# A change to a kernel

A Trainium2 kernel in raw Bass. Each change is traced through the code before it is run; then its result is given, and at the end why.

## The inputs

From the reference program:

~~~python
D_MODEL = 1024
BATCH = 1
SEQ = 256
DEPTH = 2
GRID_W = 64
CTX_LEN = 256
MLA_HEADS = 8
MLA_NOPE = 64
MLA_ROPE = 32
MLA_V = 64
MLA_Q_LORA = 256
MLA_KV_LORA = 128
MLA_SCALE = (MLA_NOPE + MLA_ROPE) ** -0.5
NA_HEADS = 4
NA_HEAD_DIM = 64
NA_WIN_R = 8
NA_WIN_C = 16
NA_COL_BLOCK = 16
NA_KEY_COLS = 32
NA_SCALE = NA_HEAD_DIM ** -0.5
FT_GROUPS = 4
FT_GROUP_DIM = 64
N_EXPERTS = 16
N_GROUPS = 4
EXPERTS_PER_GROUP = N_EXPERTS // N_GROUPS
TOP_K = 2
EXPERT_FF = 256
ROPE_THETA = 10000.0
NORM_EPS = 1e-6
Q_BLOCK = 128
NEG_INF = -1e30
N_BRANCH = 3
MLA_WIDTH = MLA_HEADS * MLA_V
NA_WIDTH = NA_HEADS * NA_HEAD_DIM
FT_WIDTH = FT_GROUPS * FT_GROUP_DIM
IN_SPLITS = (MLA_Q_LORA, MLA_KV_LORA, MLA_ROPE, NA_WIDTH, NA_WIDTH, NA_WIDTH, FT_WIDTH)
IN_WIDTH = sum(IN_SPLITS)
kernel_name = 'hybrid_mla_natten_fnet_groupmoe_block'
_drawn_inputs = setup_inputs
def setup_inputs(seed: int = 0) -> dict:
    key = jax.random.key(seed)
    ks = jax.random.split(key, 32)
    cnt = [0]
    def nrm(shape, scale):
        k = ks[cnt[0]]
        cnt[0] += 1
        return jax.random.normal(k, shape, jnp.float32) * scale
    D = D_MODEL
    L = DEPTH
    return {
        'x': nrm((BATCH, SEQ, D), 1.0),
        'c': nrm((BATCH, D), 1.0),
        'ctx': nrm((BATCH, CTX_LEN, D), 1.0),
        'c_ctx': nrm((D,), 1.0),
        'w_ada': nrm((L, D, 6 * D), 0.5 * D ** -0.5),
        'b_ada': nrm((L, 6 * D), 0.02),
        'norm1_g': 1.0 + nrm((L, D), 0.05),
        'norm2_g': 1.0 + nrm((L, D), 0.05),
        'w_in': nrm((L, D, IN_WIDTH), D ** -0.5),
        'q_norm_g': 1.0 + nrm((L, MLA_Q_LORA), 0.05),
        'w_q_up': nrm((L, MLA_Q_LORA, MLA_HEADS * (MLA_NOPE + MLA_ROPE)), MLA_Q_LORA ** -0.5),
        'kv_norm_g': 1.0 + nrm((L, MLA_KV_LORA), 0.05),
        'w_kv_up': nrm((L, MLA_KV_LORA, MLA_HEADS * (MLA_NOPE + MLA_V)), MLA_KV_LORA ** -0.5),
        'na_rpb': nrm((L, NA_HEADS, 2 * NA_WIN_R - 1, 2 * NA_WIN_C - 1), 0.1),
        'w_gate': nrm((L, D, N_BRANCH * D), D ** -0.5),
        'b_gate': nrm((L, N_BRANCH * D), 0.02),
        'w_br_mla': nrm((L, MLA_WIDTH, D), MLA_WIDTH ** -0.5),
        'w_br_na': nrm((L, NA_WIDTH, D), NA_WIDTH ** -0.5),
        'w_br_ft': nrm((L, FT_WIDTH, D), FT_WIDTH ** -0.5),
        'w_out': nrm((L, D, D), D ** -0.5),
        'router_w': nrm((D, N_EXPERTS), D ** -0.5),
        'router_bias': nrm((N_EXPERTS,), 0.01),
        'w_e_gate': nrm((L, N_EXPERTS, D, EXPERT_FF), D ** -0.5),
        'w_e_up': nrm((L, N_EXPERTS, D, EXPERT_FF), D ** -0.5),
        'w_e_down': nrm((L, N_EXPERTS, EXPERT_FF, D), EXPERT_FF ** -0.5),
        'final_norm_g': 1.0 + nrm((D,), 0.05),
    }
def setup_inputs(seed=0):
    import zlib
    import numpy as np
    out = dict(_drawn_inputs(seed))
    spreads = {}
    factors = {'q_norm_g': 6.754, 'kv_norm_g': 8.0, 'na_rpb': 8.0, 'b_gate': 5.925}
    for name, (base, spread) in spreads.items():
        noise = np.random.default_rng([zlib.crc32(name.encode()), seed]).standard_normal(out[name].shape)
        drawn = base * np.exp(spread * noise) if base else spread * noise
        out[name] = jnp.asarray(drawn.astype(out[name].dtype))
    for name, factor in factors.items():
        out[name] = (out[name] * factor).astype(out[name].dtype)
    return out
~~~

## The kernel

This version passes the check below. Parts that the changes do not touch are left out, as marked.

~~~python
from contextlib import ExitStack
import concourse.bass as bass
from concourse import mybir
import numpy as np
F32 = mybir.dt.float32
F32R = mybir.dt.float32r
ALU = mybir.AluOpType
ACT = mybir.ActivationFunctionType
AX = mybir.AxisListType.X
P = 128
D = 1024
KB = D // P
S_LAT = 256
S_CTX = 256
T = S_LAT + S_CTX
DEPTH = 2
# ... lines 17 to 22 left out
N_EXP, N_GRP = 16, 4
# ... lines 24 to 29 left out
MOD = 6 * KB
CH = 2048
CW = 256
# ... lines 33 to 36 left out
N_OUT = D // CW
# ... lines 38 to 46 left out
V_RB = V_FN + KB
V_RW = V_RB + N_EXP + 2
V_ALL = V_RW + KB * N_EXP
def build(nc, wts, xin, vecs, rope, dft, biases, out):
    ctx = ExitStack()
    with ctx:
# ... lines 53 to 62 left out
        h_hi = place("h_hi", [P, KB, T], F32R)
        h_lo = place("h_lo", [P, KB, T], F32R)
        xc = nc.alloc_sbuf_tensor_at("xc", [P, KB, T], F32, offset=h_at)
# ... lines 66 to 71 left out
        sq = place("sq", [P, 2, T], F32)
        rinv = place("rinv", [P, T], F32)
        vec = place("vec", [P, V_ALL], F32)
        ident = place("ident", [P, P], F32)
        ones = place("ones", [P, P], F32)
# ... lines 77 to 80 left out
        mod = place("mod", [P, DEPTH, MOD, 2], F32)
# ... lines 82 to 87 left out
        before = place("before", [P, P], F32)
# ... lines 89 to 126 left out
        hx_hi = place("hx_hi", [P, KB, 3 * P], F32R, A0 + 32 * K1)
        hx_lo = place("hx_lo", [P, KB, 3 * P], F32R, A0 + 44 * K1)
        perm = place("perm", [P, 4, 7 * P], F32R, A0 + 56 * K1)
        permT = place("permT", [P, 7, T], F32R, A0 + 56 * K1)
        rt = place("rt", [P, 14, 4, N_EXP], F32, R0)
# ... lines 132 to 135 left out
        sh2 = place("sh2", [P, KB, 4], F32R, R0 + 15 * 256)
        sh4 = place("sh4", [4, D], F32R, A0 + 74 * K1)
# ... lines 138 to 143 left out
        slots = place("slots", [P, 7 * P], F32, A0 + 88 * K1)
        in_slot = place("in_slot", [4, 7 * P], F32R, A0 + 88 * K1)
# ... lines 146 to 154 left out
        slot = place("slot", [P, 4], F32, S0 + 512)
# ... lines 156 to 160 left out
        bank = [ctx.enter_context(nc.psum_tensor(f"bank{i}", [P, 512], F32)) for i in range(8)]
        def sem(name):
            return ctx.enter_context(nc.semaphore(name))
        full = [sem(f"bank_full{i}") for i in range(8)]
        free = [sem(f"bank_free{i}") for i in range(8)]
# ... lines 166 to 178 left out
        xc_done = sem("xc_done")
        z_done = sem("z_done")
        stream_done = sem("stream_done")
# ... lines 182 to 188 stand in the diff
        spread_used = sem("spread_used")
        htok_done = sem("htok_done")
# ... lines 191 to 194 left out
        nsq_done = sem("nsq_done")
        acc_done = sem("acc_done")
        sum_done = sem("sum_done")
# ... lines 198 to 220 left out
        sc_done = sem("sc_done")
        gmask_done = sem("gmask_done")
        slot_done = sem("slot_done")
        perm_done = sem("perm_done")
# ... lines 225 to 241 left out
        def results(n, banks=None, chunk=False):
            got = []
            for i in range(n):
                b = banks[i] if banks else turn[0] % 8
                if not banks:
                    turn[0] += 1
                got.append((b, held[b]))
                if chunk:
                    of_chunk[b].append(held[b])
                held[b] += 1
            return got
        def nth(b, was):
            return was + 1 - sum(n < was for n in of_chunk[b])
# ... lines 255 to 270 left out
        for l in range(DEPTH):
# ... lines 272 to 296 left out
            for j in range(N_MERGE):
                gate, lead = results(6, chunk=True), results(2, chunk=True)
# ... lines 299 to 314 stand in the diff
            s["hdT"] = [results(1, [2 + i % 2])[0] for i in range(n_it)]
            s["Y"] = [results(2, [4, 5], chunk=True) for u in range(4 + n_ext)]
            s["gx"] = [results(1, [6 + i % 2])[0] for i in range(KB)]
            s["back"] = [results(1, [6 + i % 2])[0] for i in range(2 * KB)]
# ... lines 319 to 339 left out
        for l in range(DEPTH):
            n_it = plan[l]["n_it"]
# ... lines 342 to 371 left out
        def acc_from(n):
            return 5 * n + 2 if n else 0
# ... lines 374 to 393 left out
        def _(sp):
            sp.dma_start(vec[:], vecs).then_inc(vec_in, 16)
# ... lines 396 to 424 left out
        def _(pool):
            nc.gpsimd.memset(ident[:], 0.0).then_inc(consts, 1)
            nc.gpsimd.memset(ones[:], 1.0).then_inc(consts, 1)
# ... lines 428 to 467 left out
        def _(act):
# ... lines 469 to 480 left out
            def chunk_done(s):
                act.wait_ge(w_used, 2 * s + 2)
# ... lines 483 to 515 left out
            def copies(l, nt):
                n0 = l * KB
                for kb in range(KB):
# ... lines 519 to 528 left out
                    for st in range(nt // S_LAT):
                        c = slice(st * S_LAT, (st + 1) * S_LAT)
                        ins = nc.scalar.activation(h_hi[:, kb, c], tmp[:, kb % 2, c], ACT.Identity,
                                                   bias=mod[:, l, kb, st:st + 1])
                    ins.then_inc(hhi_done, 1)
            def token_block(l, kb, nt):
                b, was = plan[l]["tok"][kb]
                act.wait_ge(full[b], nth(b, was))
                nc.scalar.copy(xtok[:, 0:nt, kb * P:(kb + 1) * P], bank[b][:, 0:nt * P].rearrange("p (t k) -> p t k", k=P))\
                  .then_inc(free[b], 1)
# ... lines 539 to 550 left out
            for l in range(DEPTH):
# ... lines 552 to 580 left out
                def lat_high(i):
                    n = nq if i < 2 else T
                    act.wait_ge(latn_done, 3 * l + i + 1)
                    nc.scalar.copy(lat_hi[:, i, 0:n], lat[:, i, 0:n]).then_inc(lathi_done, 1)
# ... lines 585 to 590 left out
                for i, (b, was) in enumerate(L["nak"]):
                    nc.scalar.copy(nak[:, i, :], bank[b][:]).then_inc(free[b], 1)
                high(s0 + 6)
                chunk_done(s0 + 5)
                for i in range(0, nq // P, 2):
                    b, was = L["navu"][i]
                    nc.scalar.copy(u[:, i, :], bank[b][:, CW:2 * CW]).then_inc(ua_done, 1)
                high(s0 + 7)
                for i in (0, 2):
                    b, was = L["navu"][i]
                    nc.scalar.copy(nav[:, i, :], bank[b][:, 0:CW]).then_inc(free[b], 1)
                def spectrum(g):
                    b, was = L["ftp"][g]
                    act.wait_ge(full[b], nth(b, was))
                    nc.scalar.copy(fpq[g % 2][:], bank[b][:]).then_inc(free[b], 1)
                def fourier_high(g):
                    b, was = L["fto"][g]
                    act.wait_ge(full[b], nth(b, was))
                    t0 = (g // 2) * S_LAT
                    nc.scalar.copy(o_sp[:, 6 + g % 2, 0, t0:t0 + S_LAT], bank[b][:, 0:S_LAT]).then_inc(ohi_done, 1)
                def keys(i):
                    b, was = L["kup"][i]
                    act.wait_ge(full[b], nth(b, was))
                    nc.scalar.copy(k[0:64, 2 * i, :], bank[b][0:64, :])
                    nc.scalar.copy(k[0:64, 2 * i + 1, :], bank[b][64:128, :]).then_inc(free[b], 1)
# ... lines 616 to 625 left out
                for i in (0, 2):
                    b, was = L["vup"][i]
                    act.wait_ge(full[b], nth(b, was))
                    nc.scalar.copy(v[:, i, :], bank[b][:]).then_inc(free[b], 1)
# ... lines 630 to 632 left out
                def softmax(i):
                    kind, h, q0, k0, nk = its[i]
                    scale = MLA_SCALE if kind == "mla" else NA_SCALE
                    if i >= 2:
                        b, was = L["PT"][i - 2][-1]
                        act.wait_ge(full[b], nth(b, was))
                    for qb in range(2):
                        b, was = L["S"][i][qb]
                        act.wait_ge(max_done, 2 * (n0 + i) + qb + 1)
                        nc.scalar.activation(prob[:, i % 2, qb, 0:nk * P], bank[b][:, 0:nk * P], ACT.Exp,
                                             bias=smx[:, i % 2, 2 + qb:3 + qb], scale=scale,
# ... lines 644 to 646 left out
                def turned(i):
                    b, was = L["PT"][i][0]
                    act.wait_ge(full[b], nth(b, was))
# ... lines 650 to 655 left out
                def out_high(i):
# ... lines 657 to 660 left out
                    act.wait_ge(full[b], nth(b, was))
                    ob = h // 2 + (0 if kind == "mla" else 4)
                    nc.scalar.copy(o_sp[:, ob, 0, q0:q0 + S_LAT], bank[b][:, 0:S_LAT]).then_inc(ohi_done, 1)
# ... lines 664 to 678 left out
                for j in range(N_MERGE):
                    M = L["merge"][j]
                    for a in range(3):
# ... lines 682 to 684 left out
                        for c in range(2):
# ... lines 686 to 689 left out
                            nc.scalar.activation(g3[:, a, c, 0:nq], bank[b][:, 0:nq], ACT.Sigmoid,
                                                 bias=vec[:, col:col + 1]).then_inc(free[b], 1)
                    for c in range(2):
                        half_high(2 * s + 4 + c)
                        act.wait_ge(m_done, 2 * (N_MERGE * l + j) + c + 1)
# ... lines 695 to 701 stand in the diff
                    half_high(2 * s + 4)
# ... lines 703 to 712 stand in the diff
                block_squares(L["out"][N_OUT - 1], (KB - 2, KB - 1), nq)
                act.wait_ge(sum_done, n_norm[0])
# ... lines 715 to 724 stand in the diff
                    nc.scalar.activation(htok_hi[:, t, :], xtok[:, t, :], ACT.Identity, scale=rs[:, t:t + 1])\
# ... lines 726 to 741 stand in the diff
                    if g + N_HI < N_HALF:
                        half_high(g + N_HI)
                def silu(i):
                    b, was = L["gu"][i]
                    chunk_done(up_chunk(l, i) + 1)
                    nc.scalar.activation(s_act[:, i % 2, :], bank[b][:, 0:FF], ACT.Silu).then_inc(silu_done, 1)
                def hidden_high(i):
                    b, was = L["hdT"][i]
                    act.wait_ge(full[b], nth(b, was))
                    nc.scalar.copy(hdT_hi[:, i % 2, :], bank[b][:, 0:FF]).then_inc(hdhi_done, 1)
                def rows_high(u):
                    chunk_done(down_chunk(l, 4 * u + 3))
                    to = y_hi[:, u, :] if u < 4 else yx_hi[:, u - 4, :]
                    for c in range(2):
                        b, was = L["Y"][u][c]
                        nc.scalar.copy(to[:, c * 512:(c + 1) * 512], bank[b][:]).then_inc(yhi_done, 1)
                for i in range(n_it + 1):
                    hs = step_halves(l, i)
                    if i == 1:
# ... lines 761 to 770 stand in the diff
                        more(hs[1])
                        preload(ACT.Sqrt)
                        rows_high(3 + n_ext)
# ... lines 774 to 787 left out
        def _(dve):
            n_link = [0]
            def link(ins):
                n_link[0] += 1
                ins.then_inc(chain, 1)
                dve.wait_ge(chain, n_link[0])
            def half_low(g):
# ... lines 795 to 797 left out
                nc.vector.tensor_tensor(lo[:, ring_slot[c], o:o + HALF], raw[:, ring_slot[c], o:o + HALF],
                                        w_hi[:, g % N_HI, :].bitcast(F32), ALU.subtract).then_inc(lo_done, 1)
# ... lines 800 to 802 left out
            def chunk_done(s):
                dve.wait_ge(w_used, 2 * s + 2)
            def gather_square(n, kb, nt):
                dve.wait_ge(nsq_done, KB * n + kb + 1)
                if kb > 1:
                    dve.wait_ge(acc_done, acc_from(n) + kb - 1)
                nc.vector.tensor_tensor(rinv[:, 0:nt], sq[:, 0, 0:nt] if kb == 1 else rinv[:, 0:nt], sq[:, kb % 2, 0:nt],
                                        ALU.add).then_inc(acc_done, 1)
# ... lines 811 to 883 left out
            nc.vector.tensor_tensor(pick[:], pick[:], ident[:, 96:98], ALU.add).then_inc(pick_done, 1)
            nc.vector.tensor_copy(of_stream[:, 2:7:2], ones[:, 0:3])
            nc.vector.tensor_scalar(of_stream[:, 3:6:2], ones[:, 0:2], 0.0, None, ALU.mult).then_inc(stream_done, 1)
# ... lines 887 to 889 left out
            for l in range(DEPTH):
# ... lines 891 to 949 left out
                def fourier_low(g):
                    b, was = L["fto"][g]
                    dve.wait_ge(ohi_done, o0 + g + 1)
                    t0 = (g // 2) * S_LAT
# ... lines 954 to 974 left out
                dve.wait_ge(full[b], nth(b, was))
# ... lines 976 to 982 left out
                def maxima(i):
# ... lines 984 to 987 left out
                    for qb in range(2):
                        b, was = L["S"][i][qb]
                        dve.wait_ge(full[b], nth(b, was))
# ... lines 991 to 1001 left out
                def turned(i):
# ... lines 1003 to 1008 left out
                    dve.wait_ge(full[b], nth(b, was))
# ... lines 1010 to 1045 left out
                for j in range(N_MERGE):
# ... lines 1047 to 1073 left out
                    dve.wait_ge(full[b], nth(b, was))
# ... lines 1075 to 1077 left out
                    chunk_done(s)
                    gated(1, 1)
                    gated(2, 1)
                    merged(1)
                    merged_low(0)
# ... lines 1083 to 1091 stand in the diff
                        mod[:, l, 24:32, st:st + 1].to_broadcast([P, KB, N_EXP]), ALU.mult))
                nc.vector.tensor_reduce(shift[:], shw[:].rearrange("p s k e -> p s e k"), AX, ALU.add).then_inc(shw_done, 1)
                n_norm = 2 * l + 1
                for j in range(N_OUT):
                    if 1 <= j:
                        for kb in (2 * j - 2, 2 * j - 1):
                            if kb > 0:
# ... lines 1099 to 1129 stand in the diff
                def H(i, a, n):
                    return rt[:, i, 0:nt, a:a + n]
# ... lines 1132 to 1146 left out
                nc.vector.tensor_tensor(by_stream, by_stream, shift[:, 0:ns, :].rearrange("p s (o e) -> p s o e", o=1)
                                        .to_broadcast([P, ns, nt // ns, N_EXP]), ALU.add).then_inc(z_done, 1)
                dve.wait_ge(sc_done, l + 1)
# ... lines 1150 to 1155 left out
                def beaten(o, v):
# ... lines 1157 to 1160 left out
                    tt(wins[:, 0:nt, :, 4:8], wins[:, 0:nt, :, 4:8],
                       lower_of[:].rearrange("p (o i) j -> p o i j", o=1).to_broadcast([P, nt, 4, 4]), ALU.mult)
                    total(o, wins[:, 0:nt])
                dve.wait_ge(tables, 8)
                beaten(H(6, 4, 4), H(6, 0, 4))
# ... lines 1166 to 1171 stand in the diff
                    total(H(10, a, 4), R(8 + a // 4).rearrange("p t (g e) -> p t e g", e=PER_GRP))
# ... lines 1173 to 1179 stand in the diff
                   lower_of[:].rearrange("p h (g o) -> p h g o", o=1).to_broadcast([P, 4, 4, n_ext]), ALU.mult)
                total(ahead[:], over4[:, :, :, 0:n_ext].rearrange("p h g i -> p h (g i)"))
                link(nc.vector.scalar_tensor_tensor(out=past[:], in0=ahead[:], scalar=float(P), in1=past_of[:],
                                                    op0=ALU.mult, op1=ALU.add))
                link(nc.vector.scalar_tensor_tensor(out=H(12, 0, 4), in0=rank, scalar=P - 0.5, in1=over_t(past[:]),
                                                    op0=ALU.is_ge, op1=ALU.mult))
                tt(H(12, 0, 4), H(12, 0, 4), over_t(first_of[:]), ALU.add)
                nc.vector.tensor_tensor(H(12, 0, 4), H(12, 0, 4), rank, ALU.add).then_inc(free[b], 1)
                dve.wait_ge(free[b], was + 1)
                tt(H(12, 0, 4), H(12, 0, 4), gm, ALU.mult)
                nc.vector.tensor_reduce(slot[:, 0:nt], H(12, 0, 4), AX, ALU.add).then_inc(slot_done, 1)
                dve.wait_ge(slot_done, l + 1)
# ... lines 1192 to 1198 stand in the diff
                    dve.wait_ge(htok_done, t0 + t + 1)
                    nc.vector.scalar_tensor_tensor(out=htok_lo[:, t, :], in0=xtok[:, t, :], scalar=rs[:, t:t + 1],
# ... lines 1201 to 1211 stand in the diff
                link(nc.vector.scalar_tensor_tensor(out=H(11, 0, 4), in0=H(10, 8, 4), scalar=1.5, in1=H(10, 4, 4),
                                                    op0=ALU.is_le, op1=ALU.mult))
                total(H(11, 4, 1), H(11, 0, 4))
                link(nc.vector.reciprocal(H(11, 5, 1), H(11, 4, 1)))
# ... lines 1216 to 1233 left out
                nc.vector.tensor_copy(gxi[:, 0:n_ext], gxf[:, 0:n_ext]).then_inc(gx_done, 1)
                gathered_low(7)
                n_unit = 4 + n_ext
                def unit_gates():
                    b, was = L["gsl"][0]
                    dve.wait_ge(full[b], nth(b, was))
# ... lines 1240 to 1255 left out
                def hidden_low(i):
                    b, was = L["hdT"][i]
                    dve.wait_ge(hdhi_done, i0 + i + 1)
                    nc.vector.tensor_tensor(hdT_lo[:, i % 2, :], bank[b][:, 0:FF], hdT_hi[:, i % 2, :].bitcast(F32),
                                            ALU.subtract).then_inc(free[b], 1)
                def rows_low(u):
                    hi, to = (y_hi[:, u, :], y_lo[:, u, :]) if u < 4 else (yx_hi[:, u - 4, :], yx_lo[:, u - 4, :])
# ... lines 1263 to 1268 left out
                def onto_x(m, b, was):
                    dve.wait_ge(full[b], nth(b, was))
# ... lines 1271 to 1276 left out
                for i in range(n_it + 1):
                    hs = step_halves(l, i)
                    if i == 1:
# ... lines 1280 to 1288 stand in the diff
                        hidden_low(i - 1)
                        more(hs[0])
                        more(hs[1])
                        rows_low(3 + n_ext)
# ... lines 1293 to 1305 left out
                    if 3 <= i < 3 + n_unit:
                        nc.vector.tensor_scalar(permT[:, i - 3, 0:nq], sbr[:, 0:nq], slot_of[:, i - 3:i - 2], None,
                                                ALU.is_equal).then_inc(permT_done, 1)
# ... lines 1309 to 1324 left out
        def _(pe):
            n_sq = [0]
            def claim(res):
                b, was = res
                if was:
                    pe.wait_ge(free[b], was)
# ... lines 1331 to 1345 left out
            def norm_sum(res, n, nt):
                b, was = res[0]
                claim(res[0])
                pe.wait_ge(acc_done, acc_from(n + 1))
                parts = (rinv,) if n == 0 else (rinv, sq[:, 0, :], sq[:, 1, :])
                for i, part in enumerate(parts):
                    if i > 0:
                        pe.wait_ge(nsq_done, KB * n + KB - 2 + i)
# ... lines 1354 to 1357 left out
                ins.then_inc(sum_done, 1)
# ... lines 1359 to 1411 left out
            for l in range(DEPTH):
# ... lines 1413 to 1600 left out
                for j in range(N_MERGE):
# ... lines 1602 to 1605 left out
                    for half in range(2):
# ... lines 1607 to 1615 left out
                                if (c, a) == (0, 2):
                                    ins.then_inc(full[b], 1)
# ... lines 1618 to 1624 stand in the diff
                    claim((b, was))
                    if kb == 0:
# ... lines 1627 to 1635 stand in the diff
                def shift_rows(a):
                    b, was = L["sh4"][a]
                    claim((b, was))
                    pe.wait_ge(sh2_done, l + 1)
                    for kb in range(4):
                        ins = nc.tensor.matmul(bank[b][0:4, kb * P:(kb + 1) * P], sh2[:, 4 * a + kb, :].bitcast(F32), ident[:],
                                               start=True, stop=True)
                    ins.then_inc(full[b], 1)
                for j in range(N_OUT):
                    for res in L["out"][j]:
                        claim(res)
                    for a in range(2):
                        pe.wait_ge(lo_done, 2 * s + a + 1)
                        for c, (b, was) in enumerate(L["out"][j]):
                            for kb in range(4 * a, 4 * a + 4):
                                pe.wait_ge(mlo_done, 8 * l + kb + 1)
# ... lines 1652 to 1659 stand in the diff
                            nc.tensor.matmul(bank[b][:, 0:2 * N_EXP], ones[:], shift[:].rearrange("p s e -> p (s e)"),
                                             start=True, stop=True).then_inc(full[b], 1)
# ... lines 1662 to 1711 stand in the diff
                    ins.then_inc(full[b], 1)
                def gather(res, h, kb, c0, c1, start):
# ... lines 1714 to 1722 stand in the diff
                    for bh, wash in L["sh4"]:
                        pe.wait_ge(free[bh], wash + 1)
                    nc.tensor.matmul(bank[b][:, 0:c1 - c0], sh4[:, kb * P:(kb + 1) * P], in_slot[:, c0:c1],
                                     start=False, stop=True).then_inc(full[b], 1)
                def gathered_high(kb):
                    claim(L["gs"][kb])
                    gather(L["gs"][kb], htok_hi, kb, 0, 512, True)
                def gathered_low(kb):
                    gather(L["gs"][kb], htok_lo, kb, 0, 512, False)
# ... lines 1732 to 1737 stand in the diff
                gathered_low(3)
                gathered_high(7)
                for kb in range(4, KB):
# ... lines 1741 to 1783 left out
                def back(m, units, res):
                    b, was = res
                    claim(res)
                    for u_ in units:
                        for by, wasy in L["Y"][u_]:
                            pe.wait_ge(free[by], wasy + 1)
                        pe.wait_ge(permT_done, (0 if l == 0 else 4 + plan[0]["n_ext"]) + u_ + 1)
# ... lines 1791 to 1796 left out
                for i in range(n_it + 1):
                    if i == 1:
# ... lines 1799 to 1801 left out
                        for t in range(nt):
                            ins = nc.tensor.matmul(bank[b][:, t * P:(t + 1) * P], ones[:], diag[:, t, :], start=True, stop=True)
                        ins.then_inc(full[b], 1)
# ... lines 1805 to 1815 stand in the diff
                            gather(L["gx"][kb], htok_lo, kb, 512, n_unit * P, False)
                            shifted(L["gx"][kb], kb, 512, n_unit * P)
# ... lines 1818 to 1889 left out
def _dft_tables():
    n = np.arange(S_LAT)
    ang = 2 * np.pi * (np.outer(n, n) % S_LAT) / S_LAT
    tok = np.concatenate([np.cos(ang), np.sin(ang)], 1).reshape(2, P, 2 * S_LAT).transpose(1, 0, 2).reshape(P, -1)
# ... lines 1894 to 1909 left out
    full = np.where(seen, rpb[:, :, dr, dc], np.float32(NEG))
# ... lines 1911 to 1930 left out
~~~

## The check

Each version is built for the chip and then run in the instruction-level simulator with its race detector on. The run must end, and the outputs must be finite and agree with the reference within bounds. A version can fail by a data race, a semaphore race, a deadlock, NaN or inf, wrong values, a read of memory that it has not written, or a refusal by the build. The simulator fills memory that was never written with NaN and refuses most reads of bytes that still belong to an earlier tile.

## Change 1, to the kernel above

~~~diff
--- before.py
+++ after.py
@@ -182,7 +182,8 @@
         rs_done = sem("rs_done")
         shw_done = sem("shw_done")
         sh2_done = sem("sh2_done")
-        ind_done = sem("ind_done")
+        cum_done = sem("cum_done")
+        permx_done = sem("permx_done")
         gshi_done = sem("gshi_done")
         gxhi_done = sem("gxhi_done")
         spread_done = sem("spread_done")
@@ -299,16 +300,16 @@
                 c0, c1 = results(1, chunk=True) + results(1), results(2, chunk=True)
                 s["merge"].append({"gate": gate, "br": [[lead[0]] + c0, [lead[1]] + c1]})
             s["shift"] = results(1, [6])[0]
-            s["sh4"] = results(2, [6, 6])
+            s["sh4"] = results(2, [6, 6]) if l == 0 else []
             s["norm2"] = results(1, [7], chunk=True)
-            s["out"] = [results(2, [2 * (j % 2), 2 * (j % 2) + 1], chunk=True) for j in range(N_OUT)]
+            s["out"] = [results(1, [2 * (j % 2)]) + results(1, [2 * (j % 2) + 1], chunk=True) for j in range(N_OUT)]
             s["tok"] = [results(1, [4 + kb % 2])[0] for kb in range(KB)]
             nq = T if l == 0 else S_LAT
             n_ext = nq // P - 1
             n_it = 4 * (4 + n_ext)
             s["n_ext"], s["n_it"] = n_ext, n_it
             s["rank"] = results(1, [0])
-            s["ind"] = results(2, [0, 1])
+            s["ind"] = results(2, [0, 1]) if l == 0 else []
             s["gs"] = [results(1, [2 + kb % 6])[0] for kb in range(KB)]
             s["gsl"], s["row"] = results(1, [7]), results(1, [6])
             s["gu"] = [results(1, [i % 2], chunk=True)[0] for i in range(n_it)]
@@ -695,7 +696,7 @@
                         nc.scalar.copy(m_hi[:, 2 * j + c, 0:nq], g3[:, 0, c, 0:nq]).then_inc(mhi_done, 1)
                     s += 1
                 preload(ACT.Sqrt)
-                nt = nq // P
+                nt, ns = nq // P, nq // S_LAT
                 for j in range(N_OUT):
                     if j > 0:
                         block_squares(L["out"][j - 1], (2 * j - 2, 2 * j - 1), nq)
@@ -703,10 +704,10 @@
                     if j > 0:
                         token_block(l, 2 * j - 2, nt)
                         token_block(l, 2 * j - 1, nt)
-                    if j in (1, 2):
-                        b, was = L["sh4"][j - 1]
+                    if ns == 2 and j >= 2:
+                        b, was = L["sh4"][j - 2]
                         act.wait_ge(full[b], nth(b, was))
-                        nc.scalar.copy(sh4[:, (j - 1) * 512:j * 512], bank[b][0:4, :]).then_inc(free[b], 1)
+                        nc.scalar.copy(sh4[:, (j - 2) * 512:(j - 1) * 512], bank[b][0:4, :]).then_inc(free[b], 1)
                     if j < N_OUT - 1:
                         half_high(2 * s + 5)
                         s += 1
@@ -715,10 +716,10 @@
                 nc.scalar.activation(rs[:, 0:nt], bank[L["norm2"][0][0]][:, 0:nt], ACT.Sqrt, bias=eps[:, 0:1],
                                      scale=1.0 / D).then_inc(rs_done, 1)
                 preload(ACT.Sigmoid)
+                act.wait_ge(z_done, l + 1)
+                nc.scalar.activation(rt[:, 0, 0:nt, :], rt[:, 1, 0:nt, :], ACT.Sigmoid).then_inc(sc_done, 1)
                 token_block(l, KB - 2, nt)
                 token_block(l, KB - 1, nt)
-                act.wait_ge(z_done, l + 1)
-                nc.scalar.activation(rt[:, 0, 0:nt, :], rt[:, 1, 0:nt, :], ACT.Sigmoid).then_inc(sc_done, 1)
                 for b, was in L["tok"][KB - 2:]:
                     act.wait_ge(free[b], was + 1)
                 for t in range(nt):
@@ -726,16 +727,21 @@
                       .then_inc(htok_done, 1)
                 preload(ACT.Silu)
                 half_high(2 * s + 5)
-                n_u = (4, L["n_ext"])
-                for a in range(2):
+                n_it, n_ext = L["n_it"], L["n_ext"]
+                def slot_rows(a, c0, c1):
                     b, was = L["ind"][a]
                     act.wait_ge(full[b], nth(b, was))
-                    nc.scalar.copy(in_slot[:, 512 * a:512 * a + n_u[a] * P], bank[b][0:4, 0:n_u[a] * P]).then_inc(free[b], 1)
+                    nc.scalar.copy(in_slot[:, c0:c1], bank[b][0:4, 0:c1 - c0]).then_inc(free[b], 1)
+                def shifted(to, kb, b, n):
+                    if ns == 2:
+                        return nc.scalar.copy(to[:, kb, 0:n], bank[b][:, 0:n])
+                    return nc.scalar.activation(to[:, kb, 0:n], bank[b][:, 0:n], ACT.Identity, bias=mod[:, l, 24 + kb, 0:1])
+                if ns == 2:
+                    slot_rows(0, 0, 512)
                 for kb in range(KB):
                     b, was = L["gs"][kb]
                     act.wait_ge(full[b], nth(b, was))
-                    nc.scalar.copy(h_hi[:, kb, :], bank[b][:]).then_inc(gshi_done, 1)
-                n_it, n_ext = L["n_it"], L["n_ext"]
+                    shifted(h_hi, kb, b, 512).then_inc(gshi_done, 1)
                 i0 = 0 if l == 0 else plan[0]["n_it"]
                 u0 = 0 if l == 0 else 4 + plan[0]["n_ext"]
                 def more(g):
@@ -761,10 +767,12 @@
                         b, was = L["row"][0]
                         act.wait_ge(full[b], nth(b, was))
                         nc.scalar.copy(sbr[:, 0:nq], bank[b][:, 0:nq]).then_inc(free[b], 1)
+                        if ns == 2:
+                            slot_rows(1, 512, 512 + n_ext * P)
                         for kb in range(KB):
                             b, was = L["gx"][kb]
                             act.wait_ge(full[b], nth(b, was))
-                            nc.scalar.copy(hx_hi[:, kb, 0:n_ext * P], bank[b][:, 0:n_ext * P]).then_inc(gxhi_done, 1)
+                            shifted(hx_hi, kb, b, n_ext * P).then_inc(gxhi_done, 1)
                     if i == n_it:
                         hidden_high(i - 1)
                         more(hs[0])
@@ -1083,9 +1091,11 @@
                     merged_low(1)
                     half_low(2 * s + 5)
                     s += 1
-                link(nc.vector.tensor_copy(sh2[:, :, 0:2], mod[:, l, 24:32, :]))
-                nc.vector.tensor_tensor(sh2[:, :, 2:4], mod[:, l, 24:32, :], sh2[:, :, 0:2].bitcast(F32), ALU.subtract)\
-                  .then_inc(sh2_done, 1)
+                nt, ns = nq // P, nq // S_LAT
+                if ns == 2:
+                    link(nc.vector.tensor_copy(sh2[:, :, 0:2], mod[:, l, 24:32, :]))
+                    nc.vector.tensor_tensor(sh2[:, :, 2:4], mod[:, l, 24:32, :], sh2[:, :, 0:2].bitcast(F32), ALU.subtract)\
+                      .then_inc(sh2_done, 1)
                 for st in range(2):
                     link(nc.vector.tensor_tensor(
                         shw[:, st], vec[:, V_RW:V_RW + KB * N_EXP].rearrange("p (k e) -> p k e", e=N_EXP),
@@ -1099,31 +1109,31 @@
                                 gather_square(n_norm, kb, nq)
                     if j < N_OUT - 1:
                         low(s + 2)
-                    chunk_done(s)
                     for c in range(2):
                         b, was = L["out"][j][c]
-                        for st in range(nq // S_LAT):
+                        if c == 0:
+                            dve.wait_ge(full[b], nth(b, was))
+                        else:
+                            chunk_done(s)
+                        for st in range(ns):
                             t = slice(st * S_LAT, (st + 1) * S_LAT)
                             ins = nc.vector.scalar_tensor_tensor(
                                 out=x[:, 2 * j + c, t], in0=bank[b][:, t], scalar=mod[:, l, 16 + 2 * j + c, st:st + 1],
                                 in1=x[:, 2 * j + c, t], op0=ALU.mult, op1=ALU.add)
                         ins.then_inc(free[b], 1)
-                    for c in range(2):
-                        b, was = L["out"][j][c]
                         dve.wait_ge(free[b], was + 1)
-                        for st in range(nq // S_LAT):
+                        for st in range(ns):
                             t = slice(st * S_LAT, (st + 1) * S_LAT)
                             ins = nc.vector.tensor_scalar(xc[:, 2 * j + c, t], x[:, 2 * j + c, t],
                                                           coef[:, l, 1, 2 * j + c, st:st + 1], None, ALU.mult)
                         ins.then_inc(xc_done, 1)
-                    if j == 0:
+                    if j == 1:
                         b, was = L["shift"]
                         dve.wait_ge(full[b], nth(b, was))
                         nc.vector.tensor_copy(shift[:], bank[b][:, 0:2 * N_EXP].rearrange("p (s e) -> p s e", e=N_EXP))\
                           .then_inc(free[b], 1)
                     s += 1
                 dve.sem_inc(x_done, 1)
-                nt, ns = nq // P, nq // S_LAT
                 n_it, n_ext = L["n_it"], L["n_ext"]
                 def R(i):
                     return rt[:, i, 0:nt, :]
@@ -1166,6 +1176,13 @@
                 gm = H(7, 0, 4)
                 nc.vector.tensor_scalar(gm, H(6, 4, 4), 0.0, None, ALU.is_equal).then_inc(gmask_done, 1)
                 dve.wait_ge(gmask_done, l + 1)
+                cum = rt[:, 13, 0:4, :].rearrange("p t e -> p (t e)")[:, 0:4 * nt + 4]
+                link(nc.vector.memset(cum[:, 0:4], 0.0))
+                for t in range(nt):
+                    ins = nc.vector.tensor_tensor(cum[:, 4 * t + 4:4 * t + 8], cum[:, 4 * t:4 * t + 4], gm[:, t, :], ALU.add)
+                    if t < nt - 1:
+                        link(ins)
+                ins.then_inc(cum_done, 1)
                 of_group = gm.rearrange("p t (g o) -> p t g o", o=1).to_broadcast([P, nt, N_GRP, PER_GRP])
                 for src, a in ((1, 0), (0, 4)):
                     tt(G(R(8 + a // 4)), G(R(src)), of_group, ALU.mult)
@@ -1173,7 +1190,7 @@
                 b, was = L["rank"][0]
                 dve.wait_ge(full[b], nth(b, was))
                 rank = bank[b][:, 0:4 * nt].rearrange("p (t g) -> p t g", g=N_GRP)
-                count = bank[b][:, 16:20]
+                count = bank[b][:, 4 * nt:4 * nt + 4]
                 tt(over[:, :, 0:n_ext], count.rearrange("p (g o) -> p g o", o=1).to_broadcast([P, 4, n_ext]),
                    eps[:, 1:1 + n_ext].rearrange("p (o i) -> p o i", o=1).to_broadcast([P, 4, n_ext]), ALU.is_gt)
                 tt(over4[:, :, :, 0:n_ext], over[:, :, 0:n_ext].rearrange("p (o g) i -> p o g i", o=1).to_broadcast([P, 4, 4, n_ext]),
@@ -1192,7 +1209,7 @@
                 dve.wait_ge(slots_in, l + 1)
                 n_slot = (4 + n_ext) * P
                 for t in range(nt):
-                    nc.vector.tensor_scalar(perm[:, t, 0:n_slot], slots[:, 0:n_slot], slot[:, t:t + 1], None,
+                    nc.vector.tensor_scalar(perm[:, t, 0:512], slots[:, 0:512], slot[:, t:t + 1], None,
                                             ALU.is_equal).then_inc(perm_done, 1)
                 t0 = 0 if l == 0 else 4
                 for t in range(nt):
@@ -1201,11 +1218,20 @@
                                                    in1=htok_hi[:, t, :].bitcast(F32), op0=ALU.mult, op1=ALU.subtract)\
                       .then_inc(htlo_done, 1)
                 dve.wait_ge(htlo_done, t0 + nt)
+                for t in range(nt):
+                    ins = nc.vector.tensor_scalar(perm[:, t, 512:n_slot], slots[:, 512:n_slot], slot[:, t:t + 1], None,
+                                                  ALU.is_equal)
+                ins.then_inc(permx_done, 1)
+                dve.wait_ge(permx_done, l + 1)
+                def unshifted(to, hi, kb, b, n):
+                    if ns == 2:
+                        return nc.vector.tensor_tensor(to[:, kb, 0:n], bank[b][:, 0:n], hi[:, kb, 0:n].bitcast(F32), ALU.subtract)
+                    return nc.vector.scalar_tensor_tensor(out=to[:, kb, 0:n], in0=bank[b][:, 0:n], scalar=mod[:, l, 24 + kb, 0:1],
+                                                          in1=hi[:, kb, 0:n].bitcast(F32), op0=ALU.add, op1=ALU.subtract)
                 def gathered_low(kb):
                     b, was = L["gs"][kb]
                     dve.wait_ge(gshi_done, KB * l + kb + 1)
-                    nc.vector.tensor_tensor(h_lo[:, kb, :], bank[b][:], h_hi[:, kb, :].bitcast(F32), ALU.subtract)\
-                      .then_inc(free[b], 1)
+                    unshifted(h_lo, h_hi, kb, b, 512).then_inc(free[b], 1)
                 beaten(H(10, 8, 4), H(10, 0, 4))
                 gathered_low(0)
                 gathered_low(1)
@@ -1280,9 +1306,7 @@
                         for kb in range(KB):
                             b, was = L["gx"][kb]
                             dve.wait_ge(gxhi_done, KB * l + kb + 1)
-                            nc.vector.tensor_tensor(hx_lo[:, kb, 0:n_ext * P], bank[b][:, 0:n_ext * P],
-                                                    hx_hi[:, kb, 0:n_ext * P].bitcast(F32), ALU.subtract)\
-                              .then_inc(free[b], 1)
+                            unshifted(hx_lo, hx_hi, kb, b, n_ext * P).then_inc(free[b], 1)
                     for m in back_at(l, i):
                         onto_x(m, *L["back"][m])
                     if i == n_it:
@@ -1618,7 +1642,7 @@
                         ins.then_inc(w_used, 1)
                     s += 1
                 nt, n_it, n_ext = nq // P, L["n_it"], L["n_ext"]
-                n_unit = 4 + n_ext
+                n_unit, ns = 4 + n_ext, nq // S_LAT
                 bs, wass = L["norm2"][0]
                 def token_block(kb):
                     b, was = L["tok"][kb]
@@ -1627,9 +1651,11 @@
                         claim((bs, wass))
                     pe.wait_ge(xc_done, KB * l + kb + 1)
                     for t in range(nt):
-                        nc.tensor.matmul(bank[bs][:, 16 + t * N_EXP:16 + (t + 1) * N_EXP], xc[:, kb, t * P:(t + 1) * P],
-                                         vec[:, V_RW + kb * N_EXP:V_RW + (kb + 1) * N_EXP],
-                                         start=(kb == 0 and t == 0), stop=False, skip_group_check=True)
+                        ins = nc.tensor.matmul(bank[bs][:, 16 + t * N_EXP:16 + (t + 1) * N_EXP], xc[:, kb, t * P:(t + 1) * P],
+                                               vec[:, V_RW + kb * N_EXP:V_RW + (kb + 1) * N_EXP], start=(kb == 0 and t == 0),
+                                               stop=(kb == KB - 1 and t == nt - 1), skip_group_check=True)
+                    if kb == KB - 1:
+                        ins.then_inc(sum_done, 1)
                     for t in range(nt):
                         ins = nc.tensor.transpose(bank[b][:, t * P:(t + 1) * P], xc[:, kb, t * P:(t + 1) * P], ident[:])
                     ins.then_inc(full[b], 1)
@@ -1652,8 +1678,10 @@
                                 wh, wl = wide(s, kb, c * P)
                                 ins = three(bank[b][:, 0:nq], wh, wl, m_hi[:, kb, 0:nq], m_lo[:, kb, 0:nq],
                                             kb == 0, kb == KB - 1)
+                            if a == 1 and c == 0:
+                                ins.then_inc(full[b], 1)
                         ins.then_inc(w_used, 1)
-                        if a == 0 and j == 0:
+                        if a == 0 and j == 1:
                             b, was = L["shift"]
                             claim((b, was))
                             pe.wait_ge(shw_done, l + 1)
@@ -1662,50 +1690,39 @@
                         if a == 0 and j > 0:
                             token_block(2 * j - 2)
                             token_block(2 * j - 1)
-                            if j < 3:
-                                shift_rows(j - 1)
+                            if ns == 2 and j >= 2:
+                                shift_rows(j - 2)
                     s += 1
-                n = 2 * l + 1
-                pe.wait_ge(acc_done, acc_from(n + 1))
-                for i, part in enumerate((rinv, sq[:, 0, :], sq[:, 1, :])):
-                    if i > 0:
-                        pe.wait_ge(nsq_done, KB * n + KB - 2 + i)
+                def sums_of(part):
                     for t in range(nt):
                         nc.tensor.matmul(bank[bs][:, t:t + 1], part[:, t * P:(t + 1) * P], ones[:, 0:1], start=False,
                                          stop=False, skip_group_check=True)
-                for kb in (KB - 2, KB - 1):
-                    pe.wait_ge(xc_done, KB * l + kb + 1)
-                    for t in range(nt):
-                        ins = nc.tensor.matmul(bank[bs][:, 16 + t * N_EXP:16 + (t + 1) * N_EXP], xc[:, kb, t * P:(t + 1) * P],
-                                               vec[:, V_RW + kb * N_EXP:V_RW + (kb + 1) * N_EXP], start=False,
-                                               stop=(kb == KB - 1 and t == nt - 1), skip_group_check=True)
-                ins.then_inc(sum_done, 1)
-                for kb in (KB - 2, KB - 1):
-                    b, was = L["tok"][kb]
-                    claim((b, was))
-                    for t in range(nt):
-                        ins = nc.tensor.transpose(bank[b][:, t * P:(t + 1) * P], xc[:, kb, t * P:(t + 1) * P], ident[:])
-                    ins.then_inc(full[b], 1)
+                n = 2 * l + 1
+                pe.wait_ge(acc_done, acc_from(n + 1))
+                sums_of(rinv)
+                pe.wait_ge(nsq_done, KB * n + KB - 1)
+                sums_of(sq[:, 0, :])
+                token_block(KB - 2)
+                pe.wait_ge(nsq_done, KB * n + KB)
+                sums_of(sq[:, 1, :])
+                token_block(KB - 1)
                 b, was = L["rank"][0]
                 claim((b, was))
                 pe.wait_ge(tables, 1)
-                pe.wait_ge(gmask_done, l + 1)
-                gm = rt[:, 7, 0:nt, 0:4]
-                nc.tensor.matmul(bank[b][:, 0:4 * nt], before[:], gm, start=True, stop=False)
-                for t in range(nt - 1):
-                    n = nt - 1 - t
-                    nc.tensor.matmul(bank[b][:, 4 * (t + 1):4 * nt], ones[:], rt[:, 7, t:t + 1, 0:4].to_broadcast([P, n, 4]),
-                                     start=False, stop=(t == nt - 2))
-                for t in range(nt):
-                    ins = nc.tensor.matmul(bank[b][:, 16:20], ones[:], rt[:, 7, t, 0:4], start=(t == 0), stop=(t == nt - 1))
-                ins.then_inc(full[b], 1)
+                pe.wait_ge(cum_done, l + 1)
+                nc.tensor.matmul(bank[b][:, 0:4 * nt + 4], ones[:],
+                                 rt[:, 13, 0:4, :].rearrange("p t e -> p (t e)")[:, 0:4 * nt + 4], start=True, stop=True)
+                nc.tensor.matmul(bank[b][:, 0:4 * nt], before[:], rt[:, 7, 0:nt, 0:4], start=False, stop=True,
+                                 skip_group_check=True).then_inc(full[b], 1)
                 t0 = 0 if l == 0 else 4
-                pe.wait_ge(stream_done, 1)
-                for a, (c0, c1) in enumerate(((0, 512), (512, n_unit * P))):
+                def slot_rows(a, c0, c1):
                     b, was = L["ind"][a]
                     claim((b, was))
+                    if a == 0:
+                        pe.wait_ge(stream_done, 1)
+                    else:
+                        pe.wait_ge(permx_done, l + 1)
                     for t in range(nt):
-                        pe.wait_ge(perm_done, t0 + t + 1)
                         o = 2 + t // 2
                         ins = nc.tensor.matmul(bank[b][0:4, 0:c1 - c0], of_stream[:, o:o + 4], perm[:, t, c0:c1],
                                                start=(t == 0), stop=(t == nt - 1))
@@ -1714,9 +1731,16 @@
                     b, was = res
                     for t in range(nt):
                         pe.wait_ge(htok_done if h is htok_hi else htlo_done, t0 + t + 1)
-                        nc.tensor.matmul(bank[b][:, 0:c1 - c0], h[:, t, kb * P:(kb + 1) * P], perm[:, t, c0:c1],
-                                         start=(start and t == 0), stop=False)
+                        if start and c0 == 0:
+                            pe.wait_ge(perm_done, t0 + t + 1)
+                        last = ns == 1 and not start and t == nt - 1
+                        ins = nc.tensor.matmul(bank[b][:, 0:c1 - c0], h[:, t, kb * P:(kb + 1) * P], perm[:, t, c0:c1],
+                                               start=(start and t == 0), stop=last)
+                        if last:
+                            ins.then_inc(full[b], 1)
                 def shifted(res, kb, c0, c1):
+                    if ns == 1:
+                        return
                     b, was = res
                     bi, wasi = L["ind"][c0 // 512]
                     pe.wait_ge(free[bi], wasi + 1)
@@ -1732,6 +1756,8 @@
                     shifted(L["gs"][kb], kb, 0, 512)
                 for kb in range(6):
                     gathered_high(kb)
+                if ns == 2:
+                    slot_rows(0, 0, 512)
                 for kb in range(3):
                     gathered_low(kb)
                 gathered_high(6)
@@ -1805,11 +1831,16 @@
                         b, was = L["gsl"][0]
                         claim((b, was))
                         pe.wait_ge(g4_done, l + 1)
+                        pe.wait_ge(permx_done, l + 1)
                         for u_ in range(n_unit):
                             for t in range(nt):
                                 ins = nc.tensor.matmul(bank[b][:, 8 * u_:8 * u_ + 8], perm[:, t, u_ * P:(u_ + 1) * P],
                                                        g48[:, t, :], start=(t == 0), stop=(t == nt - 1))
                         ins.then_inc(full[b], 1)
+                        if ns == 2:
+                            slot_rows(1, 512, n_unit * P)
+                        else:
+                            pe.wait_ge(permx_done, l + 1)
                         for kb in range(KB):
                             claim(L["gx"][kb])
                             gather(L["gx"][kb], htok_hi, kb, 512, n_unit * P, True)
~~~

### Trace

1. Hunks in order.
- Semaphores: `ind_done` goes; `cum_done` and `permx_done` come.
- Plan: `sh4` (bank 6 twice) and `ind` (banks 0, 1) exist only for l=0. In each `out` pair, only the second bank stays a chunk result.
- ACT, out loop: `ns` is added, and the sh4 copies move from j=1,2 to j=2,3.
- ACT, after the norm: the sigmoid moves ahead of the last two token copies.
- ACT, gather: `slot_rows(0)` runs before the gs copies and `slot_rows(1)` at i==1. At l=1 the shift is an Identity bias from `mod`.
- DVE: sh2 only for ns==2; out halves handled one at a time; the shift copy moves to j==1; `cum` goes into rt index 13; `count` moves to column 4*nt; perm is split at column 512; `unshifted` is added.
- PE: a `full` increment for out c==0; the shift matmul at j==1; sh4 at j>=2; `token_block` takes kb 6 and 7 and signals `sum_done`; rank becomes two matmuls; slot_rows is split; `gather` signals `full` itself at l=1.

2. Do the out counts agree? For each j the first bank is a plain result, so `nth` expects one `full` increment. PE gives it once, at `if a == 1 and c == 0`, on the last matmul of c=0. Bank 2*(j%2)+1 stays a chunk result, and DVE waits for `chunk_done(s)` before reading it. When DVE reads bank 0, PE may be writing bank 1, which is a different bank.
xc is placed at `h_at`, so writing xc early could hit h readers. Those are earlier PE matmuls, and the Trainium skill's TensorE page says matmuls complete in program order. The c=0 `full` therefore covers them.

3. Bank 6 holds shift, sh4[0], sh4[1] in that plan order.
- PE issues shift at j=1, a=0. DVE frees it at the end of its j=1.
- shift_rows(0) at j=2 claims it, and ACT frees it in its j=2 copy `(j - 2) * 512:(j - 1) * 512` = 0:512.
- shift_rows(1) at j=3 claims it next, and ACT's j=3 copy writes 512:1024.
PE's later waits on out banks do not feed DVE's j=1 work, so no cycle forms. At l=1 bank 6 goes from shift to gs[4], freed by the same DVE copy. sh2 is unwritten by layer 1's guarded block, but its only printed reader, `shift_rows`, is guarded by ns==2.

4. Norm sums. `token_block(0)` has the only start=True on bank 7, clearing its written bits, and the first sums overwrite columns 0:nt. Sums of rinv, sq[0] and sq[1] all precede `token_block(KB - 1)`, whose last router matmul increments `sum_done`. The waits KB*n+7 and KB*n+8 match the old KB*n+KB-2+i for i=1,2. The later transposes write bank 5 while ACT reads bank 7.
Could the ACT reorder deadlock? `token_block(7)` claims bank 5, which ACT freed for kb=5 inside j=3. ACT then needs z_done, which DVE makes from the sums. PE's rank needs cum_done, which needs sc_done. None of these needs ACT's copies for kb=6 or 7. The copies then wait for `full` increments that PE issued before its rank wait, so the order is sound.

5. cum. For nt=4 it has 20 columns and for nt=2 it has 12, inside the 64 floats of index 13. The memset is linked; trips t=0,1,2 are linked; t=3 increments cum_done. Block t holds the sum of gm over earlier tiles, and the last block holds the total.
`ones` times cum gives the cross-partition sums in 0:4*nt and the count at 4*nt:4*nt+4. The second matmul, start=False, adds `before` times gm onto columns whose bits the first one set. This equals the old rank and count. gm precedes cum_done through DVE's own wait on gmask_done. At l=1 the memset follows DVE's layer 0 wait on rank's `full`, so PE has finished reading.
Does another name live in index 13 across this span? The printed uses stop at index 12, and the intervening lines are left out; nothing printed conflicts.

6. The split perm. `slots` and `in_slot` share A0+88K, so ACT writing in_slot early could destroy slot numbers that DVE still needs for perm columns 512 on. slot_rows(0) writes only 0:512. PE issues its matmuls after gathered_high(0..5), each of which waited perm_done up to t0+4, so DVE has finished slots 0:512. DVE's later read is 512:n_slot, disjoint bytes. The second write, 512:896, follows PE's `permx_done` wait. Thus the overlap is ordered on both sides.
The missing perm_done wait in slot_rows(0) is covered by those same gathers. For gx, c0=512 skips perm_done, but permx_done was waited before gsl and covers the extra columns; the first 512 were already waited for.

7. permT shares perm's bytes and is written from i=3. At i==1 DVE waits gxhi_done, which follows gx's `full`; gsl and slot_rows(1) come earlier on PE. All perm reads are complete by then.

8. Bank order for ind.
- Bank 0: rank, ind[0], then gu[0]. slot_rows(0) waits for DVE to free rank; ACT frees ind[0] before its gs loop, and PE's `shifted` waits for that.
- Bank 1: ind[1] then gu[1]. slot_rows(1) is now in PE's i==1 block, the first statement of that iteration. The gu issue lines are left out. ACT's shape, with `hidden_high(i - 1)` at the end, agrees with gu(i) issued at step i, after the block.
ACT takes row, ind[1], gx; PE makes row, gsl, ind[1], gx. ACT does not wait on gsl, and DVE frees it separately. There is no cycle.

9. Layer 1 gathers: nt=2, n_slot=640. `last` holds at t=1 of the low pass, carrying stop and `full`; `shifted` returns before touching the empty `ind`. One increment per result, as before.
ACT writes bank plus `mod[:, l, 24 + kb, 0:1]`, and DVE computes (bank + same scalar) - hi. Both take one PSUM input and a [P,1] SBUF scalar, which is legal. Stream 0 is the only stream at nq=256. Empty slots now hold the shift instead of zero, but permT's is_equal columns give them weight zero, and the values are finite.

10. DVE ordering of permx: the last of nt instructions increments, and DVE executes strictly in order, then waits. slots_in was waited earlier. ACT's token copies now come later, but htok still follows ACT's waits on `free` for both, so xtok is complete before use.

11. Weighing: no fault is established. The riskiest new access is ACT's early in_slot write over slots, closed by the column split at 512 together with `pe.wait_ge(perm_done, t0 + t + 1)` and slot_rows(1)'s `pe.wait_ge(permx_done, l + 1)`. Residual doubt lies in index 13 and PE's gu order, both in omitted lines. The forecast is a pass.

Verdict before the run: it passes the check (chance of passing: 83 in 100).

### Result

The version passed the check. It also gave the right result on a Trainium2 chip.

## Why change 1 passed

A near version deadlocked:

~~~text
DeadlockException: Deadlock detected!
simulate(): machine quiescent with 19 timeline(s) still parked — deadlock:
  core 0 I-13812: parked on SemWait { wait: SyncWait { sync_type: semaphore, id: 114, ant_name: Some("bank_free6"), wait_mode: sem_ge_imm, wait_value: Some(59), wait_reg: None }, receive_overhead_ns: 12 }
  core 0 I-15182: parked on SemWait { wait: SyncWait { sync_type: semaphore, id: 96, ant_name: Some("barrier_Pool_Activation_PE_DVE_SP_gather"), wait_mode: sem_ge_imm, wait_value: Some(4), wait_reg: None }, receive_overhead_ns: 8 }
[cut]
~~~

From that version to this one:

~~~diff
--- before.py
+++ after.py
@@ -301,5 +301,5 @@
                 s["merge"].append({"gate": gate, "br": [[lead[0]] + c0, [lead[1]] + c1]})
             s["shift"] = results(1, [6])[0]
-            s["sh4"] = results(2, [6, 6])
+            s["sh4"] = results(2, [6, 6]) if l == 0 else []
             s["norm2"] = results(1, [7], chunk=True)
             s["out"] = [results(1, [2 * (j % 2)]) + results(1, [2 * (j % 2) + 1], chunk=True) for j in range(N_OUT)]
@@ -310,5 +310,5 @@
             s["n_ext"], s["n_it"] = n_ext, n_it
             s["rank"] = results(1, [0])
-            s["ind"] = results(2, [0, 1])
+            s["ind"] = results(2, [0, 1]) if l == 0 else []
             s["gs"] = [results(1, [2 + kb % 6])[0] for kb in range(KB)]
             s["gsl"], s["row"] = results(1, [7]), results(1, [6])
~~~

The place most easily broken is the plan's count of PSUM results per bank. `results` raises `held[b]` for every planned use, and `claim` then waits `pe.wait_ge(free[b], was)`. So each planned result whose bank is claimed again needs one `free` increment at run time. In layer 1 the change stops producing them: `shift_rows` and the sh4 copies run only under `ns == 2`, `slot_rows` likewise, and `shifted` returns at `ns == 1`. The plan matches through `s["sh4"] = results(2, [6, 6]) if l == 0 else []` and the same condition on `s["ind"]`.

The near version differs only there. Its layer 1 still planned two sh4 results on bank 6 and one ind result on each of banks 0 and 1, none of them written or freed. Its message shows a wait on `bank_free6` for 59 that never comes. Likely this is PE's claim of layer 1's gs[4], which is on bank 2 + 4 % 6 = 6 and whose count included two frees that nothing gives; the message names the semaphore, not the instruction's source line. Banks 0 and 1 would have been one short too, for layer 1's first gu on each; that is not the wait shown.

The rule comes from the code, and the message agrees with it.

The trace in hindsight. Step 3 decided it: "At l=1 bank 6 goes from shift to gs[4], freed by the same DVE copy", which is the count the near version gets wrong; step 9 adds the empty `ind`. For banks 0 and 1 at layer 1 no step recounts the claims. Step 6 says "each of which waited perm_done up to t0+4"; that holds for layer 0, where nt=4, and slot_rows(0) runs only there. Recounted, cum's 20 and 12 columns, the 640 slots at layer 1 and 512:896 at layer 0 are right. Steps 5 and 8 rested on left-out lines: other uses of rt index 13 and where gu is issued. The pass settles both doubts for this run.

To carry over. When a change makes a layer skip a PSUM result, check that the plan which counts that bank's results skips it under the same condition, since a planned result that nobody frees blocks the next claim of the bank.
